# A change to a kernel

A Trainium2 kernel in Tile for eight cores. Each change is traced through the code before it is run; then its result is given, and at the end why.

## The inputs

From the reference program:

~~~python
D_MODEL = 1024
BATCH = 1
SEQ = 128
DEPTH = 2
DEC_BATCH = 1
DEC_SEQ = 256
PAST_LEN = 128
GRID_W = 64
MIX_WIDTH = D_MODEL
A_WIDTH = MIX_WIDTH // 2
A_HEADS = 4
A_V_DIM = A_WIDTH // A_HEADS
A_QK_DIM = A_V_DIM // 2
B_WIDTH = MIX_WIDTH // 4
C_WIDTH = MIX_WIDTH - A_WIDTH - B_WIDTH
C_GROUPS = 4
C_GROUP_DIM = C_WIDTH // C_GROUPS
CHUNK = 128
CONV_W = 3
D_FF = 4 * D_MODEL
Q_BLOCK = 128
ROPE_BASE = 10000.0
ROPE_AXIS_DIM = A_QK_DIM // 2
IN_WIDTH = 3 * A_WIDTH + 3 * B_WIDTH + 2 * C_WIDTH
EPS = 1e-6
kernel_name = 'hybrid_diffattn_conv_chunkmlp_prefix_dit'
_drawn_inputs = setup_float32
def setup_float32(seed: int = 0) -> dict:
    key = jax.random.key(0)
    ks = jax.random.split(key, 24)
    n = lambda k, s, sc: jax.random.normal(k, s, jnp.float32) * sc
    return {
        'x_prompt': n(ks[0], (BATCH, SEQ, D_MODEL), 1.0),
        'x_sample': n(ks[1], (DEC_BATCH, DEC_SEQ, D_MODEL), 1.0),
        'cache_k': n(ks[2], (DEC_BATCH, DEPTH, PAST_LEN, A_HEADS, 2 * A_QK_DIM), 1.0),
        'cache_v': n(ks[3], (DEC_BATCH, DEPTH, PAST_LEN, A_HEADS, A_V_DIM), 1.0),
        'c': n(ks[4], (DEC_BATCH, D_MODEL), 1.0),
        'c_ctx': n(ks[5], (D_MODEL,), 1.0),
        'w_mod': n(ks[6], (DEPTH, D_MODEL, 6 * D_MODEL), 0.5 * D_MODEL ** -0.5),
        'b_mod': n(ks[7], (DEPTH, 6 * D_MODEL), 0.02),
        'norm_mix': 1.0 + n(ks[8], (DEPTH, D_MODEL), 0.02),
        'norm_mlp': 1.0 + n(ks[9], (DEPTH, D_MODEL), 0.02),
        'w_in': n(ks[10], (DEPTH, D_MODEL, IN_WIDTH), D_MODEL ** -0.5),
        'lam_q1': n(ks[11], (DEPTH, A_QK_DIM), 0.1),
        'lam_k1': n(ks[12], (DEPTH, A_QK_DIM), 0.1),
        'lam_q2': n(ks[13], (DEPTH, A_QK_DIM), 0.1),
        'lam_k2': n(ks[14], (DEPTH, A_QK_DIM), 0.1),
        'subln': 1.0 + n(ks[15], (DEPTH, A_V_DIM), 0.02),
        'conv_w': n(ks[16], (DEPTH, CONV_W, B_WIDTH), CONV_W ** -0.5),
        'conv_b': n(ks[17], (DEPTH, B_WIDTH), 0.02),
        'w_s': n(ks[18], (DEPTH, C_GROUPS, CHUNK, CHUNK), CHUNK ** -0.5),
        'b_s': 1.0 + n(ks[19], (DEPTH, C_GROUPS, CHUNK), 0.02),
        'w_out': n(ks[20], (DEPTH, MIX_WIDTH, D_MODEL), MIX_WIDTH ** -0.5),
        'w_up': n(ks[21], (DEPTH, D_MODEL, D_FF), D_MODEL ** -0.5),
        'w_down': n(ks[22], (DEPTH, D_FF, D_MODEL), D_FF ** -0.5),
        'norm_final': 1.0 + n(ks[23], (D_MODEL,), 0.02),
    }
def setup_float32(seed=0):
    import zlib
    import numpy as np
    out = dict(_drawn_inputs(seed))
    spreads = {}
    factors = {'norm_mix': 2.843,
     'norm_mlp': 4.576,
     'lam_q1': 6.32,
     'lam_k1': 6.1,
     'lam_q2': 7.442,
     'lam_k2': 8.0,
     'subln': 64.0,
     'conv_b': 24.869,
     'b_s': 25.344,
     'norm_final': 8.447,
     'cache_k': 8.0,
     'cache_v': 8.0}
    for name, (base, spread) in spreads.items():
        noise = np.random.default_rng([zlib.crc32(name.encode()), seed]).standard_normal(out[name].shape)
        drawn = base * np.exp(spread * noise) if base else spread * noise
        out[name] = __import__('jax').numpy.asarray(drawn.astype(out[name].dtype))
    for name, factor in factors.items():
        out[name] = (out[name] * factor).astype(out[name].dtype)
    return out
def setup_inputs():
    return {k: jnp.asarray(v).astype(jnp.bfloat16) for k, v in setup_float32(0).items()}
~~~

## The kernel

This version passes the check below.

~~~python
import heapq
import math
from contextlib import ExitStack
import ml_dtypes
import numpy as np
from concourse import bass, mybir
BF = mybir.dt.bfloat16
F32 = mybir.dt.float32
AF = mybir.ActivationFunctionType
OP = mybir.AluOpType
AX = mybir.AxisListType
ET = mybir.EngineType
G = [list(range(8))]
D = 1024
EPS = 1e-6
OFF = -200.0
def input_shard_spec():
    ax = ("core_a", "core_b", "hbm")
    return {
        "x_prompt": (None, None, ax),
        "x_sample": (None, None, ax),
        "w_out": (None, None, ax),
        "w_up": (None, None, ax),
        "w_down": (None, ax, None),
        "norm_mix": (None, ax),
        "norm_mlp": (None, ax),
        "norm_final": (ax,),
    }
def _tables():
    ident = np.eye(128, dtype=np.float32)
    perm = np.zeros((128, 128), np.float32)
    for m in range(128):
        perm[m ^ 16, m] = 1.0
    s = np.arange(256)
    row, col = s // 64, s % 64
    inv = 10000.0 ** (-np.arange(0, 32, 2, dtype=np.float64) / 32)
    cos = np.zeros((128, 256), np.float32)
    sin = np.zeros((128, 256), np.float32)
    for ch in range(128):
        c = ch % 64
        pos = row if c < 32 else col
        i = c % 32
        ang = pos * inv[i % 16]
        cos[ch] = np.cos(ang)
        sin[ch] = -np.sin(ang) if i < 16 else np.sin(ang)
    hot = np.zeros((128, 128), np.float32)
    hot[0, :64] = 1.0
    hot[1, 64:] = 1.0
    small = np.zeros((128, 16), np.float32)
    for n, c0 in ((3, 0), (4, 3)):
        for h in range(2):
            for T in range(n):
                for m in range(2):
                    small[h * 2 * n + T * 2 + m, c0 + T] = 1.0
    for i in range(128):
        small[i, 7 + (1 - i % 2)] = OFF
    bf = np.concatenate([perm, hot], axis=1).astype(ml_dtypes.bfloat16)
    f = np.ascontiguousarray(np.concatenate([cos, sin, perm, small], axis=1))
    return ident.astype(ml_dtypes.bfloat16), bf, f
def kernel(tc, ins, outs):
    with ExitStack() as es:
        _body(tc, tc.nc, ins, outs, es)
def _body(tc, nc, ins, outs, es):
    lam_init = [0.8 - 0.6 * math.exp(-0.3 * d) for d in range(2)]
    cst = es.enter_context(tc.sbuf_pool(name="cst", bufs=1))
    wts = es.enter_context(tc.sbuf_pool(name="wts", bufs=1))
    per = es.enter_context(tc.sbuf_pool(name="per", bufs=1))
    tmp = es.enter_context(tc.sbuf_pool(name="tmp", bufs=1))
    psp = es.enter_context(tc.psum_pool(name="psp", bufs=8))
    es.enter_context(tc.manual_schedule(engines={ET.PE, ET.Activation, ET.DVE, ET.SP}))
    def psum(shape, name, dt=F32):
        return psp.tile(shape, dt, name=name, tag="ps")
    last_pe = [None]
    def mm(out, lhsT, rhs, start=True, stop=True):
        last_pe[0] = nc.tensor.matmul(out, lhsT, rhs, start=start, stop=stop)
    def tr(out, in_, idn):
        last_pe[0] = nc.tensor.transpose(out, in_, idn)
    nc.scalar.preload_act_table_set("natural_log_exp_and_others")
    t_ident, t_bf, t_f = _tables()
    d_ident = nc.inline_tensor(t_ident)
    d_bf = nc.inline_tensor(t_bf)
    d_f = nc.inline_tensor(t_f)
    rowsA = cst.tile([20, 128], BF, name="rowsA")
    rowsB = cst.tile([23, 128], BF, name="rowsB")
    idt = cst.tile([128, 128], BF, name="idt")
    tab = cst.tile([128, 256], BF, name="tab")
    tabf = cst.tile([128, 656], F32, name="tabf")
    ident = idt[:]
    perm = tab[:, 0:128]
    hot = tab[0:2, 128:256]
    cosT, sinT, permf = tabf[:, 0:256], tabf[:, 256:512], tabf[:, 512:640]
    xin = cst.tile([128, 3, 128], BF, name="xin")
    wmodA = wts.tile([128, 2, 8, 128], BF, name="wmodA")
    wmodB = [wts.tile([128, 8, 512], BF, name="wmodB0"), wts.tile([128, 8, 768], BF, name="wmodB1")]
    win = [wts.tile([128, 3, 8, 128], BF, name=f"win{l}") for l in range(2)]
    wo = [wts.tile([128, 8, 128], BF, name=f"wo{l}") for l in range(2)]
    wup = [wts.tile([128, 8, 512], BF, name=f"wup{l}") for l in range(2)]
    wdn = [wts.tile([128, 4, 1024], BF, name=f"wdn{l}") for l in range(2)]
    wsn = cst.tile([128, 2, 2, 128], BF, name="wsn")
    bsr = cst.tile([2, 2, 128], BF, name="bsr")
    ck = cst.tile([128, 2, 128], BF, name="ck")
    cv = cst.tile([128, 2, 128], BF, name="cv")
    lamr = cst.tile([1, 4, 128], BF, name="lamr")
    nc.scalar.dma_start(out=rowsA[0:8, :], in_=ins["c_ctx"][:].rearrange("(k p) -> k p", p=128))
    nc.scalar.dma_start(out=rowsA[8:16, :], in_=ins["c"][0, :].rearrange("(k p) -> k p", p=128))
    nc.scalar.dma_start(out=idt[:], in_=d_ident[:, :])
    nc.scalar.dma_start(out=rowsA[18:20, :], in_=ins["norm_mix"][:, :])
    nc.scalar.dma_start(out=xin[:, 1:3, :], in_=ins["x_sample"][0].rearrange("(b p) d -> p b d", p=128))
    nc.scalar.dma_start(out=xin[:, 0, :], in_=ins["x_prompt"][0, :, :])
    pid = nc.sync.partition_id()
    pv = nc.vector.partition_id()
    sel = (pv + 2) // 8 + pv // 4
    bview = ins["b_mod"]
    def brow(out, l, lo, n, w):
        nc.sync.dma_start(
            out=out.unsqueeze(1),
            in_=bview[l, lo:].rearrange("(c a p) -> a c p", a=w, p=128)[:, bass.ds(pid, 1), :],
        )
    nc.sync.dma_start(
        out=rowsA[16:18, :].unsqueeze(1),
        in_=bview[0, 0:2048].rearrange("(s r p) -> s r p", s=2, r=8)[:, bass.ds(pid, 1), :],
    )
    srcA = ins["w_mod"][0, :, 0:2048].rearrange("(k p) (s r j) -> p s k r j", p=128, s=2, r=8)
    for s in (1, 0):
        nc.sync.dma_start(out=wmodA[:, s, :, :].unsqueeze(2), in_=srcA[:, s, :, bass.ds(pid, 1), :])
    tq = [
        pid + 8 * (pid // 4) + 4 * ((pid + 2) // 8),
        pid + 4 + 6 * (pid // 4),
        pid + 8 + 4 * (pid // 4) + 2 * ((pid + 2) // 8),
    ]
    tq = [nc.s_assert_within(v, 0, 21) for v in tq]
    def load_win(l, T, gate):
        src = ins["w_in"][l].rearrange("(k p) (c j) -> p k c j", p=128, j=128)
        return [
            nc.sync.dma_start(out=win[l][:, T, k : k + 4, :].unsqueeze(2), in_=src[:, k : k + 4, bass.ds(tq[T], 1), :])
            for k in (0, 4)
        ]
    for T in range(3):
        src = ins["w_in"][0].rearrange("(k p) (c j) -> p k c j", p=128, j=128)
        nc.sync.dma_start(out=win[0][:, T, :, :].unsqueeze(2), in_=src[:, :, bass.ds(tq[T], 1), :])
    def loads():
        nonl = []
        src = ins["w_mod"][0, :, :].rearrange("(k p) (c j) -> p k c j", p=128, j=512)
        for k in (0, 4):
            yield lambda k=k: nc.sync.dma_start(
                out=wmodB[0][:, k : k + 4, :].unsqueeze(2), in_=src[:, k : k + 4, bass.ds(pid + 4, 1), :]
            ), 1.6
        yield lambda: nc.sync.dma_start(out=tabf[:], in_=d_f[:, :]), 1.0
        yield lambda: nc.sync.dma_start(out=tab[:], in_=d_bf[:, :]), 0.2
        yield lambda: brow(rowsB[0:4, :], 0, 2048, 4, 4), 0.1
        yield lambda: brow(rowsB[4:10, :], 1, 0, 6, 6), 0.1
        yield lambda: nc.sync.dma_start(out=rowsB[10:12, :], in_=ins["norm_mlp"][:, :]), 0.1
        yield lambda: nc.sync.dma_start(out=rowsB[12:13, :], in_=ins["norm_final"][:].unsqueeze(0)), 0.1
        yield lambda: nc.sync.dma_start(
            out=rowsB[13:19, :].unsqueeze(1),
            in_=ins["conv_w"][:, :, :].flatten().rearrange("(a h c) -> a h c", h=2, c=128)[:, bass.ds(pid % 2, 1), :],
        ), 0.1
        yield lambda: nc.sync.dma_start(
            out=rowsB[19:21, :].unsqueeze(1),
            in_=ins["conv_b"][:, :].rearrange("a (h c) -> a h c", h=2)[:, bass.ds(pid % 2, 1), :],
        ), 0.1
        yield lambda: nc.sync.dma_start(out=rowsB[21:23, :], in_=ins["subln"][:, :]), 0.1
        yield lambda: nc.sync.dma_start(
            out=ck[:].unsqueeze(2),
            in_=ins["cache_k"][0].rearrange("l t h c -> t l h c")[:, :, bass.ds(pid % 4, 1), :],
        ), 0.4
        yield lambda: nc.sync.dma_start(
            out=cv[:].unsqueeze(2),
            in_=ins["cache_v"][0].rearrange("l t h c -> t l h c")[:, :, bass.ds(pid % 4, 1), :],
        ), 0.4
        for l in range(2):
            yield lambda l=l: nc.sync.dma_start(
                out=wsn[:, l, :, :].unsqueeze(1),
                in_=ins["w_s"][l].rearrange("(h g) p q -> p h g q", h=2)[:, bass.ds(pid % 2, 1), :, :],
            ), 0.4
        yield lambda: nc.sync.dma_start(
            out=bsr[:].unsqueeze(2),
            in_=ins["b_s"][:, :, :].rearrange("l (h g) p -> g l h p", h=2)[:, :, bass.ds(pid % 2, 1), :],
        ), 0.1
        for i, n in enumerate(("lam_q1", "lam_k1", "lam_q2", "lam_k2")):
            yield lambda i=i, n=n: nc.sync.dma_start(out=lamr[:, i, :], in_=ins[n][:, :].flatten().unsqueeze(0)), 0.1
        yield None, 0.0
        for l in range(2):
            if l == 1:
                src1 = ins["w_mod"][1].rearrange("(k p) (c j) -> p k c j", p=128, j=768)
                for k in range(0, 8, 2):
                    yield lambda k=k: nc.sync.dma_start(
                        out=wmodB[1][:, k : k + 2, :].unsqueeze(2), in_=src1[:, k : k + 2, bass.ds(pid, 1), :]
                    ), 1.2
                srci = ins["w_in"][1].rearrange("(k p) (c j) -> p k c j", p=128, j=128)
                for T in range(3):
                    for k in (0, 4):
                        yield lambda T=T, k=k: nc.sync.dma_start(
                            out=win[1][:, T, k : k + 4, :].unsqueeze(2), in_=srci[:, k : k + 4, bass.ds(tq[T], 1), :]
                        ), 0.73
            wos = ins["w_out"][l].rearrange("(k p) j -> p k j", p=128)
            for k in (0, 4):
                yield lambda l=l, k=k, wos=wos: nc.sync.dma_start(out=wo[l][:, k : k + 4, :], in_=wos[:, k : k + 4, :]), 0.73
            ups = ins["w_up"][l].rearrange("(k p) j -> p k j", p=128)
            for i in range(4):
                yield lambda l=l, i=i, ups=ups: nc.sync.dma_start(
                    out=wup[l][:, 2 * i : 2 * i + 2, :], in_=ups[:, 2 * i : 2 * i + 2, :]
                ), 0.8
            dns = ins["w_down"][l].rearrange("(f p) j -> p f j", p=128)
            for i in range(4):
                yield lambda l=l, i=i, dns=dns: nc.sync.dma_start(out=wdn[l][:, i, :], in_=dns[:, i, :]), 0.8
    def weights():
        gated = False
        for fn, dt in loads():
            if fn is None:
                gated = True
                continue
            d = fn()
            if gated:
                tc.add_manual_dep(
                    d.ins, last_pe[0].ins.name,
                    mybir.DependencyInfo(mybir.DependencyClass.Sync, mybir.DependencyReason.DATA), reason="pace",
                )
                yield 0.0, 1.5 * dt
            else:
                yield 0.0, 0.05
    ones = cst.tile([128, 128], BF, name="ones")
    onesf = cst.tile([8, 128], F32, name="onesf")
    epsc = cst.tile([128, 1], F32, name="epsc")
    nc.vector.memset(ones[:], 1.0)
    nc.vector.memset(onesf[:], 1.0)
    nc.vector.memset(epsc[:], EPS)
    ubP = [per.tile([128, 130], BF, name=f"ubP{l}") for l in range(2)]
    ubS = [per.tile([128, 258], BF, name=f"ubS{l}") for l in range(2)]
    for l in range(2):
        for u, w in ((ubP[l], 130), (ubS[l], 258)):
            nc.vector.memset(u[:, 0:1], 0.0)
            nc.vector.memset(u[:, w - 1 : w], 0.0)
    colA = cst.tile([128, 20], F32, name="colA")
    pt = psum([128, 20], "pt", BF)
    tr(pt[:], rowsA[:], ident[0:20, 0:20])
    nc.vector.tensor_copy(colA[:], pt[:])
    cc8 = colA[:, 0:16]
    th = cst.tile([128, 16], F32, name="th")
    ex = cst.tile([128, 16], F32, name="ex")
    csil = cst.tile([128, 8, 4], BF, name="csil")
    csf = cst.tile([128, 16], F32, name="csf")
    num = cst.tile([128, 16], F32, name="num")
    nc.scalar.activation(th[:], cc8, AF.Abs)
    nc.scalar.activation(ex[:], th[:], AF.Exp, scale=-1.0)
    nc.vector.tensor_scalar(out=num[:], in0=cc8, scalar1=0.0, scalar2=None, op0=OP.is_ge)
    nc.vector.tensor_tensor(out=num[:], in0=num[:], in1=ex[:], op=OP.max)
    nc.vector.tensor_tensor(out=num[:], in0=num[:], in1=cc8, op=OP.mult)
    nc.vector.tensor_scalar(out=ex[:], in0=ex[:], scalar1=1.0, scalar2=None, op0=OP.add)
    nc.vector.reciprocal(ex[:], ex[:])
    nc.vector.tensor_tensor(out=csf[:], in0=num[:], in1=ex[:], op=OP.mult)
    def hilo(dst, src, a):
        nc.vector.tensor_copy(dst[0], src)
        nc.vector.tensor_tensor(out=dst[1], in0=src, in1=dst[0], op=OP.subtract)
    hilo(
        [csil[:, :, 0:2].rearrange("p k m -> p m k"), csil[:, :, 2:4].rearrange("p k m -> p m k")],
        csf[:].rearrange("p (m k) -> p m k", m=2), 2,
    )
    def add_pair(out, ps, bias):
        n = out.shape[1]
        lo = tmp.tile([128, 6, 2], F32, name="plo", bufs=2)
        nc.vector.tensor_copy(lo[:, 0:n, :], ps[:, :, 2:4])
        nc.vector.tensor_tensor(out=out, in0=ps[:, :, 0:2], in1=lo[:, 0:n, :], op=OP.add)
        if bias is not None:
            nc.vector.tensor_tensor(out=out, in0=out, in1=bias.unsqueeze(2).to_broadcast([128, n, 2]), op=OP.add)
    xres = [None] * 3
    xps = psum([128, 3, 128], "xps", BF)
    for t in range(3):
        tr(xps[:, t, :], xin[:, t, :], ident)
    x0 = per.tile([128, 3, 128], F32, name="x0")
    nc.vector.tensor_copy(x0[:], xps[:])
    for t in range(3):
        xres[t] = x0[:, t, :]
    pmA = psum([128, 2, 4], "pmA")
    for s in (1, 0):
        for k in range(8):
            mm(pmA[:, s, :], wmodA[:, s, k, :], csil[:, k, :], start=(k == 0), stop=(k == 7))
    modA = cst.tile([128, 2, 2], F32, name="modA")
    add_pair(modA[:], pmA[:], colA[:, 16:18])
    A1 = [cst.tile([128, 2], F32, name=f"A1_{l}") for l in range(2)]
    A2 = [cst.tile([128, 2], F32, name=f"A2_{l}") for l in range(2)]
    nc.vector.tensor_scalar(
        out=A1[0][:], in0=modA[:, 1, :], scalar1=1.0, scalar2=colA[:, 18:19], op0=OP.add, op1=OP.mult
    )
    def bcast(t, dst, src, sems=1):
        pass
    def sumsq(t, x):
        sq = tmp.tile([128, 128], BF, name=f"sq{t}", bufs=1)
        nc.scalar.activation(sq[:], x, AF.Square)
        pss = psum([1, 128], "pss")
        mm(pss[:], ones[:, 0:1], sq[:])
        ssr = tmp.tile([1, 128], F32, name=f"ssr{t}", bufs=2)
        nc.scalar.activation(ssr[:], pss[:], AF.Copy)
        return ssr
    def gather_norm(t, pay, ssr, w, name, tag, bufs):
        xall = tmp.tile([128, 8, w], BF, name=name, tag=tag, bufs=bufs)
        ssall = tmp.tile([8, 128], F32, name=f"ssall{t}", bufs=2)
        with tc.collective(replica_groups=G, shared_outs=[xall[:], ssall[:]], sems=2, stream=f"s{t}") as cc:
            i0 = cc.remote_dma_broadcast_einops(xall[:], pay[:], remote_sem=cc.sems[0], repeat="R p f -> S p R f")
            i1 = cc.remote_dma_broadcast_einops(ssall[:], ssr[:], remote_sem=cc.sems[1], repeat="R p f -> S (R p) f")
            cc.wait_inc(cc.sems[0], i0, acquire=[xall[:]])
            cc.wait_inc(cc.sems[1], i1, acquire=[ssall[:]])
        return xall, ssall
    def gather(stream, dst, src):
        with tc.collective(replica_groups=G, shared_outs=[dst], sems=1, stream=stream) as cc:
            i0 = cc.remote_dma_broadcast_einops(dst, src, remote_sem=cc.sems[0], repeat="R p f -> S p R f")
            cc.wait_inc(cc.sems[0], i0, acquire=[dst])
    s0p = cst.tile([128, 4], BF, name="s0p")
    sall = {}
    for l in range(2):
        for kind in ("in", "up"):
            sall[l, kind] = cst.tile([128, 8, 4], BF, name=f"sall{l}{kind}")
    xa = [None] * 3
    ss0 = {}
    for i, t in enumerate((1, 2, 0)):
        m = min(t, 1)
        A = A1[0][:, m : m + 1]
        pay = tmp.tile([128, 256], BF, name=f"pay0_{t}")
        nc.vector.tensor_scalar(out=pay[:, 0:128], in0=xres[t], scalar1=A, scalar2=None, op0=OP.mult)
        nc.vector.scalar_tensor_tensor(
            out=pay[:, 128:256], in0=xres[t], scalar=A, in1=pay[:, 0:128], op0=OP.mult, op1=OP.subtract
        )
        ssr = sumsq(t, xres[t])
        xa[t] = gather_norm(t, pay, ssr, 256, f"xalw{t}", f"recv{t}", 1)
        if i == 0:
            hilo([s0p[:, 0:2], s0p[:, 2:4]], modA[:, 0, :], 2)
            gather("mv", sall[0, "in"][:], s0p[:])
    modv = [cst.tile([128, 6, 2], F32, name=f"modv{l}") for l in range(2)]
    gA2 = [cst.tile([128, 2], F32, name=f"gA2_{l}") for l in range(2)]
    gA1 = cst.tile([128, 2], F32, name="gA1")
    gfin = cst.tile([128, 2], F32, name="gfin")
    colB = cst.tile([128, 23], F32, name="colB")
    modp = [cst.tile([128, 4, 2], F32, name="modp0"), cst.tile([128, 6, 2], F32, name="modp1")]
    modg = [cst.tile([128, 8, 8], F32, name="modg0"), cst.tile([128, 8, 12], F32, name="modg1")]
    def mod_send(l):
        n = 4 if l == 0 else 6
        pm = psum([128, 6, 4], "pmB")
        for j in range(n):
            for k in range(8):
                mm(pm[:, j, :], wmodB[l][:, k, j * 128 : j * 128 + 128], csil[:, k, :], start=(k == 0), stop=(k == 7))
        b0 = 0 if l == 0 else 4
        add_pair(modp[l][:], pm[:, 0:n, :], colB[:, b0 : b0 + n])
        gather("mv", modg[l][:], modp[l][:].rearrange("p a b -> p (a b)"))
    def mod_recv(l):
        n, s0 = (4, 2) if l == 0 else (6, 0)
        v = modg[l][:].rearrange("p r (j m) -> p (r j) m", m=2).rearrange("p (s q) m -> p s q m", q=8)
        nc.vector.tensor_copy(modv[l][:, s0:6, :].unsqueeze(2), v[:, :, bass.ds(pv, 1), :])
        nc.vector.tensor_scalar(
            out=A2[l][:], in0=modv[l][:, 4, :], scalar1=1.0, scalar2=colB[:, 10 + l : 11 + l], op0=OP.add, op1=OP.mult
        )
        nc.vector.tensor_tensor(out=gA2[l][:], in0=modv[l][:, 2, :], in1=A2[l][:], op=OP.mult)
        if l == 1:
            nc.vector.tensor_scalar(
                out=A1[1][:], in0=modv[1][:, 1, :], scalar1=1.0, scalar2=colA[:, 19:20], op0=OP.add, op1=OP.mult
            )
            nc.vector.tensor_tensor(out=gA1[:], in0=modv[0][:, 5, :], in1=A1[1][:], op=OP.mult)
            nc.vector.tensor_scalar(
                out=gfin[:], in0=modv[1][:, 5, :], scalar1=colB[:, 12:13], scalar2=None, op0=OP.mult
            )
            hilo([sall[1, "in"][:, :, 0:2], sall[1, "in"][:, :, 2:4]], v[:, 0, :, :], 2)
        hilo([sall[l, "up"][:, :, 0:2], sall[l, "up"][:, :, 2:4]], v[:, 3 - s0, :, :], 2)
    brows = {}
    def bias_rows(l, kind):
        n = 3 if kind == "in" else 4
        c0 = 0 if kind == "in" else 3
        pb = psum([128, 4, 4], "pb")
        for T in range(n):
            for k in range(8):
                w = win[l][:, T, k, :] if kind == "in" else wup[l][:, k, T * 128 : T * 128 + 128]
                mm(pb[:, T, :], w, sall[l, kind][:, k, :], start=(k == 0), stop=(k == 7))
        bc = tmp.tile([128, 4, 2], F32, name="bc", bufs=2)
        add_pair(bc[:, 0:n, :], pb[:, 0:n, :], None)
        b2 = tmp.tile([128, 2, 2 * n], BF, name=f"b2{kind}", bufs=2)
        hilo([b2[:, 0, :], b2[:, 1, :]], bc[:, 0:n, :].rearrange("p a b -> p (a b)"), 2)
        yield 0.9, 0.6
        pb2 = psum([4 * n, 128], "pb2", BF)
        tr(pb2[:], b2[:].rearrange("p a b -> p (a b)"), ident)
        lh = cst.tile([4 * n, n, 128], BF, name=f"lh{l}{kind}")
        nc.vector.tensor_tensor(
            out=lh[:], in0=pb2[:].unsqueeze(1).to_broadcast([4 * n, n, 128]),
            in1=tabf[0 : 4 * n, 640 + c0 : 640 + c0 + n].unsqueeze(2).to_broadcast([4 * n, n, 128]), op=OP.mult,
        )
        brows[l, kind] = lh
        yield 0.1, 0.1
    diag = [cst.tile([128, 3, 128], BF, name=f"diag{l}") for l in range(2)]
    wsT = [cst.tile([128, 2, 128], BF, name=f"wsT{l}") for l in range(2)]
    ckT = cst.tile([128, 2, 128], BF, name="ckT")
    subc = cst.tile([128, 2], F32, name="subc")
    nl = cst.tile([128, 2], F32, name="nl")
    def consts():
        pb = psum([128, 23], "ptB", BF)
        tr(pb[:], rowsB[:], ident[0:23, 0:23])
        nc.vector.tensor_copy(colB[:], pb[:])
        yield 0.1, 0.2
        pk = psum([128, 2, 128], "pk", BF)
        for l in range(2):
            tr(pk[:, l, :], ck[:, l, :], ident)
        nc.vector.tensor_copy(ckT[:], pk[:])
        yield 0.1, 0.2
        pw = psum([128, 2, 2, 128], "pw", BF)
        for l in range(2):
            for g in range(2):
                tr(pw[:, l, g, :], wsn[:, l, g, :], ident)
        for l in range(2):
            nc.vector.tensor_copy(wsT[l][:], pw[:, l, :, :])
        yield 0.1, 0.2
        for l in range(2):
            for j in range(3):
                c0 = 13 + l * 3 + j
                nc.scalar.activation(diag[l][:, j, :], ident, AF.Copy, scale=colB[:, c0 : c0 + 1])
            nc.vector.tensor_scalar(
                out=subc[:, l : l + 1], in0=colB[:, 21 + l : 22 + l], scalar1=1.0 - lam_init[l], scalar2=None, op0=OP.mult
            )
        lm = cst.tile([1, 2, 128], F32, name="lm")
        nc.vector.tensor_tensor(out=lm[:], in0=lamr[:, 0:4:2, :], in1=lamr[:, 1:4:2, :], op=OP.mult)
        ls = cst.tile([1, 4], F32, name="ls")
        nc.vector.reduce_sum(ls[:], lm[:].rearrange("o a (l d) -> o (a l) d", l=2), axis=AX.X)
        le = cst.tile([1, 4], F32, name="le")
        nc.scalar.activation(le[:], ls[:], AF.Exp)
        ld = cst.tile([1, 2], F32, name="ld")
        nc.vector.tensor_tensor(out=ld[:], in0=le[:, 2:4], in1=le[:, 0:2], op=OP.subtract)
        yield 0.0, 1.0
        pl = psum([128, 2], "pl")
        mm(pl[:], onesf[0:1, :], ld[:])
        for l in range(2):
            nc.vector.tensor_scalar(out=nl[:, l : l + 1], in0=pl[:, l : l + 1], scalar1=-lam_init[l], scalar2=None, op0=OP.add)
        yield 0.1, 0.1
    ready = {}
    def prep0():
        yield from bias_rows(0, "in")
        ready["in", 0] = True
    def prep0b():
        mod_send(0)
        yield 1.0, 3.0
        mod_recv(0)
        ready["mod", 0] = True
        yield 0.0, 0.5
    def prep0c():
        while not ready.get(("mod", 0)):
            yield "wait"
        yield from bias_rows(0, "up")
        ready["up", 0] = True
    def prep1():
        mod_send(1)
        yield 1.5, 3.0
        mod_recv(1)
        ready["mod", 1] = True
        yield 0.0, 0.5
        yield from bias_rows(1, "in")
        ready["in", 1] = True
    def prep1b():
        while not ready.get(("mod", 1)):
            yield "wait"
        yield from bias_rows(1, "up")
        ready["up", 1] = True
    NC = 0.075
    XG = 2.3
    kvst = {}
    shared = [[None] * 3 for _ in range(2)]
    def norm_scale(t, m, ssall, n):
        pr = psum([128, 128], "pr")
        mm(pr[:], onesf[:], ssall[:])
        lnt = tmp.tile([128, 128], F32, name=f"lnt{t}")
        nc.scalar.activation(lnt[:], pr[:], AF.Ln, bias=epsc[:], scale=1.0 / D)
        rs = tmp.tile([128, 128], F32, name=f"rs{t}", bufs=2)
        nc.scalar.activation(rs[:], lnt[:], AF.Exp, scale=-0.5)
        sg = tmp.tile([n, 128], BF, name=f"sg{t}{n}")
        nc.scalar.activation(sg[:], lnt[0:n, :], AF.Exp, scale=0.5, bias=tabf[0:n, 647 + m : 648 + m])
        return rs, sg
    def residual(t, l, which, ps, g, gA, Anext, x, xA, name, w=None):
        pay = tmp.tile([128, 128], BF, name=f"pay{t}", bufs=2)
        nc.vector.scalar_tensor_tensor(out=pay[:], in0=ps, scalar=gA, in1=xA, op0=OP.mult, op1=OP.add)
        xn = per.tile([128, 128], F32, name=name)
        nc.vector.scalar_tensor_tensor(out=xn[:], in0=ps, scalar=g, in1=x, op0=OP.mult, op1=OP.add)
        return pay, xn[:]
    def times(t, x, A):
        xA = tmp.tile([128, 128], F32, name=f"xA{t}", bufs=1)
        nc.vector.tensor_scalar(out=xA[:], in0=x, scalar1=A, scalar2=None, op0=OP.mult)
        return xA[:]
    def stream(t):
        m = min(t, 1)
        x = xres[t]
        xall, ssall = xa[t]
        for l in range(2):
            while not ready.get(("in", l)):
                yield "wait"
            ps = psum([128, 3, 128], "psin")
            for T in range(3):
                fine = l == 0 and T < 2
                for k in range(8):
                    mm(ps[:, T, :], win[l][:, T, k, :], xall[:, k, 0:128], start=(T == 0 and k == 0), stop=False)
                    if fine:
                        mm(ps[:, T, :], win[l][:, T, k, :], xall[:, k, 128:256], start=False, stop=False)
                if T == 0:
                    rs, sg = norm_scale(t, m, ssall, 12)
            for T in range(3):
                mm(ps[:, T, :], brows[l, "in"][:, T, :], sg[:], start=False, stop=(T == 2))
            qkv = tmp.tile([128, 3, 128], BF, name=f"qkv{t}", bufs=2)
            if l == 0:
                qkf = tmp.tile([128, 2, 128], F32, name=f"qkf{t}")
                nc.vector.tensor_tensor(
                    out=qkf[:], in0=ps[:, 0:2, :], in1=rs[:].unsqueeze(1).to_broadcast([128, 2, 128]), op=OP.mult
                )
                nc.vector.tensor_tensor(out=qkv[:, 2, :], in0=ps[:, 2, :], in1=rs[:], op=OP.mult)
                qk0 = qkf
            else:
                nc.vector.tensor_tensor(
                    out=qkv[:], in0=ps[:], in1=rs[:].unsqueeze(1).to_broadcast([128, 3, 128]), op=OP.mult
                )
                qk0 = qkv
            yield (47 if l == 0 else 31) * NC, 0.7
            ub = (ubS if t else ubP)[l]
            uo = 1 + max(t - 1, 0) * 128
            kv = tmp.tile([128, 2, 128], BF, name=f"kv{t}", bufs=2)
            if t:
                o = (t - 1) * 128
                pp = psum([128, 2, 128], "pperm")
                mm(pp[:], permf if l == 0 else perm, qk0[:, 0:2, :])
            pv_ = psum([128, 128], "pvt", BF)
            tr(pv_[:], qkv[:, 2, :], ident)
            nc.scalar.activation(kv[:, 1, :], pv_[:], AF.Copy)
            if t:
                m1 = tmp.tile([128, 2, 128], F32, name=f"m1{t}")
                m2 = tmp.tile([128, 2, 128], F32, name=f"m2{t}")
                qk = tmp.tile([128, 2, 128], BF, name=f"qk{t}", bufs=2)
                nc.vector.tensor_tensor(
                    out=m1[:], in0=qk0[:, 0:2, :], in1=cosT[:, o : o + 128].unsqueeze(1).to_broadcast([128, 2, 128]),
                    op=OP.mult,
                )
                nc.vector.tensor_tensor(
                    out=m2[:], in0=pp[:], in1=sinT[:, o : o + 128].unsqueeze(1).to_broadcast([128, 2, 128]), op=OP.mult
                )
                nc.vector.tensor_tensor(out=qk[:], in0=m1[:], in1=m2[:], op=OP.add)
                q, kk = [qk[:, 0, :]], qk[:, 1, :]
                if l == 0:
                    ql = tmp.tile([128, 128], BF, name=f"ql{t}")
                    nc.vector.tensor_tensor(out=m1[:, 0, :], in0=m1[:, 0, :], in1=m2[:, 0, :], op=OP.add)
                    nc.vector.tensor_tensor(out=ql[:], in0=m1[:, 0, :], in1=q[0], op=OP.subtract)
                    q.append(ql[:])
            else:
                q, kk = [qk0[:, 0, :]], qk0[:, 1, :]
            nc.vector.tensor_tensor(out=ub[:, uo : uo + 128], in0=qk0[:, 1, :], in1=qkv[:, 2, :], op=OP.mult)
            shared[l][t] = (kk, kv[:, 1, :])
            if t == 0:
                pkt = psum([128, 128], "pkt", F32 if l == 0 else BF)
                if l == 0:
                    mm(pkt[:], kk, idf[:])
                else:
                    tr(pkt[:], kk, ident)
                nc.scalar.activation(kv[:, 0, :], pkt[:], AF.Copy)
                kvall = per.tile([128, 8, 256], BF, name=f"kvall{l}")
                gather("kv", kvall[:], kv[:].rearrange("p a b -> p (a b)"))
                kvst[l] = kvall
            yield 0.4, (1.3 if t else 0.3)
            if t:
                while shared[l][1] is None or shared[l][2] is None:
                    yield "wait"
                blocks = [(ckT[:, l, :], cv[:, l, :]), shared[l][1], shared[l][2]]
            else:
                blocks = [shared[l][0]]
            nb = len(blocks)
            pss = [psum([128, nb, 128], f"psc{c}") for c in range(2)]
            for c in range(2):
                r = slice(c * 64, c * 64 + 64)
                for b, (kb, _) in enumerate(blocks):
                    for i, qi in enumerate(q):
                        mm(pss[c][:, b, :], qi[r], kb[r], start=(i == 0), stop=(i == len(q) - 1))
            nm = tmp.tile([128, 2], F32, name=f"nm{t}", bufs=2)
            p = tmp.tile([128, 2, nb * 128], BF, name=f"p{t}")
            sm = tmp.tile([128, 2], F32, name=f"sm{t}", bufs=2)
            for c in range(2):
                s2 = pss[c][:].rearrange("p b k -> p (b k)")
                nc.vector.reduce_max(nm[:, c : c + 1], s2, axis=AX.X)
                nc.vector.tensor_scalar(
                    out=nm[:, c : c + 1], in0=nm[:, c : c + 1], scalar1=-0.125, scalar2=None, op0=OP.mult
                )
                nc.scalar.activation(
                    p[:, c, :], s2, AF.Exp, bias=nm[:, c : c + 1], scale=0.125, accum_out=sm[:, c : c + 1]
                )
            res = tmp.tile([128, 3, 128], BF, name=f"res{t}")
            pcm = psum([128, 2, 128], "pcm")
            for j in range(3):
                mm(pcm[:, 0, :], diag[l][:, j, :], ub[:, uo - 1 + j : uo + 127 + j], start=(j == 0), stop=(j == 2))
            mm(pcm[:, 1, :], hot, bsr[:, l, :], start=True, stop=False)
            for g in range(2):
                mm(pcm[g * 64 : g * 64 + 64, 1, :], kv[:, 1, g * 64 : g * 64 + 64], wsT[l][:, g, :], start=False, stop=True)
            rc = tmp.tile([128, 2], F32, name=f"rc{t}", bufs=2)
            dg = tmp.tile([128, 2, 128], BF, name=f"dg{t}")
            nc.vector.scalar_tensor_tensor(
                out=res[:, 1, :], in0=pcm[:, 0, :], scalar=colB[:, 19 + l : 20 + l], in1=qk0[:, 0, :], op0=OP.add, op1=OP.mult
            )
            nc.vector.reciprocal(rc[:, 0:1], sm[:, 0:1])
            nc.vector.tensor_scalar(out=dg[:, 0, :], in0=ident, scalar1=rc[:, 0:1], scalar2=None, op0=OP.mult)
            nc.vector.tensor_tensor(out=res[:, 2, :], in0=pcm[:, 1, :], in1=qk0[:, 0, :], op=OP.mult)
            nc.vector.reciprocal(rc[:, 1:2], sm[:, 1:2])
            nc.vector.tensor_scalar(
                out=dg[:, 1, :], in0=ident, scalar1=rc[:, 1:2], scalar2=nl[:, l : l + 1], op0=OP.mult, op1=OP.mult
            )
            yield (2 * nb * len(q) + 6) * NC, (2.2 if t else 1.4)
            pa = psum([128, nb, 128], "pa")
            for b in range(nb):
                for c in range(2):
                    mm(pa[:, b, :], p[:, c, b * 128 : b * 128 + 128], dg[:, c, :], start=(c == 0), stop=(c == 1))
            aT = tmp.tile([128, nb, 128], BF, name=f"aT{t}")
            nc.scalar.activation(aT[:], pa[:], AF.Copy)
            yield 2 * nb * NC, 0.6
            po = psum([128, 128], "po")
            for b, (_, vb) in enumerate(blocks):
                mm(po[:], vb, aT[:, b, :], start=(b == 0), stop=(b == nb - 1))
            sq = tmp.tile([128, 128], BF, name=f"osq{t}")
            nc.scalar.activation(sq[:], po[:], AF.Square)
            yield nb * NC, 0.4
            pn = psum([128, 128], "pn")
            mm(pn[:], ones[:], sq[:])
            lnt = tmp.tile([128, 128], F32, name=f"lno{t}")
            nc.scalar.activation(lnt[:], pn[:], AF.Ln, bias=epsc[:], scale=1.0 / 128)
            ro = tmp.tile([128, 128], F32, name=f"ro{t}")
            nc.scalar.activation(ro[:], lnt[:], AF.Exp, scale=-0.5)
            nc.vector.scalar_tensor_tensor(
                out=res[:, 0, :], in0=po[:], scalar=subc[:, l : l + 1], in1=ro[:], op0=OP.mult, op1=OP.mult
            )
            mine = tmp.tile([128, 128], BF, name=f"mine{t}", bufs=2)
            nc.vector.tensor_copy(mine[:].unsqueeze(1), res[:, bass.ds(sel, 1), :])
            mall = tmp.tile([128, 8, 128], BF, name=f"mall{t}")
            gather(f"s{t}", mall[:], mine[:])
            while not ready.get(("mod", l)):
                yield "wait"
            xA = times(t, x, A2[l][:, m : m + 1])
            yield NC, 1.2 + XG
            pw = psum([128, 128], "pwo")
            for k in range(8):
                mm(pw[:], wo[l][:, k, :], mall[:, k, :], start=(k == 0), stop=(k == 7))
            pay, x = residual(
                t, l, 0, pw[:], modv[l][:, 2, m : m + 1], gA2[l][:, m : m + 1], None, x, xA, f"xa{l}_{t}"
            )
            yield 8 * NC, 0.9
            ssr = sumsq(t, x)
            xall, ssall = gather_norm(t, pay, ssr, 128, f"xall{t}", f"xall{t}", 2)
            yield NC, XG - 0.4
            while not ready.get(("up", l)):
                yield "wait"
            pu = [psum([128, 2, 128], f"pu{h}") for h in range(2)]
            a1 = tmp.tile([128, 4, 128], BF, name=f"a1{t}")
            a2 = tmp.tile([128, 4, 128], BF, name=f"a2{t}")
            for f in range(4):
                for k in range(8):
                    mm(pu[f // 2][:, f % 2, :], wup[l][:, k, f * 128 : f * 128 + 128], xall[:, k, :], start=(f % 2 == 0 and k == 0), stop=False)
                if f == 0:
                    rs, sg = norm_scale(t, m, ssall, 16)
                if f == 1:
                    for g in range(2):
                        mm(pu[0][:, g, :], brows[l, "up"][:, g, :], sg[:], start=False, stop=(g == 1))
                    nc.scalar.activation(a1[:, 0:2, :], pu[0][:], AF.Relu)
                    nc.vector.tensor_tensor(out=a2[:, 0:2, :], in0=a1[:, 0:2, :], in1=a1[:, 0:2, :], op=OP.mult)
            for f in (2, 3):
                mm(pu[1][:, f - 2, :], brows[l, "up"][:, f, :], sg[:], start=False, stop=(f == 3))
            nc.scalar.activation(a1[:, 2, :], pu[1][:, 0, :], AF.Relu)
            nc.vector.tensor_scalar(out=a1[:, 3, :], in0=pu[1][:, 1, :], scalar1=0.0, scalar2=None, op0=OP.max)
            nc.vector.tensor_tensor(out=a2[:, 2:4, :], in0=a1[:, 2:4, :], in1=a1[:, 2:4, :], op=OP.mult)
            rs2 = tmp.tile([128, 128], F32, name=f"rs2{t}")
            nc.vector.tensor_tensor(out=rs2[:], in0=rs[:], in1=rs[:], op=OP.mult)
            Anext = A1[1][:, m : m + 1] if l == 0 else colB[:, 12:13]
            yield 40 * NC, 0.6
            part = tmp.tile([128, 8, 128], BF, name=f"part{t}")
            pd = [psum([128, 4, 128], f"pd{h}") for h in range(2)]
            for k in range(8):
                for f in range(4):
                    mm(
                        pd[k // 4][:, k % 4, :], wdn[l][:, f, k * 128 : k * 128 + 128], a2[:, f, :],
                        start=(f == 0), stop=(f == 3),
                    )
                if k == 3:
                    nc.scalar.activation(part[:, 0:4, :], pd[0][:], AF.Copy)
                if k == 5:
                    nc.scalar.activation(part[:, 4:6, :], pd[1][:, 0:2, :], AF.Copy)
            nc.vector.tensor_copy(part[:, 6:8, :], pd[1][:, 2:4, :])
            recv = tmp.tile([128, 8, 128], BF, name=f"recv{t}", tag=f"recv{t}")
            with tc.collective(replica_groups=G, shared_outs=[recv[:]], sems=1, stream=f"s{t}") as cc:
                i0 = cc.remote_dma_broadcast_einops(recv[:], part[:], remote_sem=cc.sems[0], rearrange="R p S f -> S p R f")
                cc.wait_inc(cc.sems[0], i0, acquire=[recv[:]])
            while l == 0 and not ready.get(("mod", 1)):
                yield "wait"
            xA = times(t, x, Anext)
            yield 32 * NC, 0.6 + XG + 0.3
            pr = psum([128, 128], "prs")
            for k in range(8):
                mm(pr[:], ident, recv[:, k, :], start=(k == 0), stop=(k == 7))
            t1 = tmp.tile([128, 128], F32, name=f"t1{t}")
            nc.vector.tensor_tensor(out=t1[:], in0=pr[:], in1=rs2[:], op=OP.mult)
            gA = gA1 if l == 0 else gfin
            pay, x = residual(
                t, l, 1, t1[:], modv[l][:, 5, m : m + 1], gA[:, m : m + 1], None, x, xA, f"xb{l}_{t}"
            )
            yield 8 * NC, 1.0
            if l == 0:
                ssr = sumsq(t, x)
                xall, ssall = gather_norm(t, pay, ssr, 128, f"xall{t}", f"xall{t}", 2)
                yield NC, XG - 0.4
        py = psum([128, 128], "py", BF)
        tr(py[:], pay[:], ident)
        yt = tmp.tile([128, 128], BF, name=f"yt{t}")
        nc.vector.tensor_copy(yt[:], py[:])
        ssr = sumsq(t, x)
        yall, ssall = gather_norm(t, yt, ssr, 128, f"yall{t}", f"mall{t}", 1)
        yield 2 * NC, XG
        pr = psum([128, 1], "prf")
        mm(pr[:], ssall[:], onesf[:, 0:1])
        ln1 = tmp.tile([128, 1], F32, name=f"ln1{t}")
        nc.scalar.activation(ln1[:], pr[:], AF.Ln, bias=epsc[:], scale=1.0 / D)
        rs1 = tmp.tile([128, 1], F32, name=f"rs1{t}")
        nc.scalar.activation(rs1[:], ln1[:], AF.Exp, scale=-0.5)
        yo = tmp.tile([128, 1024], BF, name=f"yo{t}", tag=f"part{t}")
        nc.vector.tensor_scalar(
            out=yo[:], in0=yall[:].rearrange("p a b -> p (a b)"), scalar1=rs1[:], scalar2=None, op0=OP.mult
        )
        if t == 0:
            nc.sync.dma_start(out=outs[0][0, :, :], in_=yo[:])
        else:
            nc.sync.dma_start(out=outs[1][0, (t - 1) * 128 : t * 128, :], in_=yo[:])
        yield 0.1, 0.1
    def kvout(l):
        while l not in kvst:
            yield "wait"
        nc.sync.dma_start(out=outs[2][0, l, :, :, :], in_=kvst[l][:, 0:4, 0:128])
        nc.sync.dma_start(out=outs[3][0, l, :, :, :], in_=kvst[l][:, 0:4, 128:256])
        yield 0.0, 0.1
    idf = cst.tile([128, 128], F32, name="idf")
    nc.vector.tensor_copy(idf[:], ident)
    T0 = 12.0
    gens = [
        (0.0, weights()),
        (T0 + 1.0, prep0()),
        (T0 + 1.6, consts()),
        (T0 + 1.5, stream(1)),
        (T0 + 2.5, stream(2)),
        (T0 + 3.5, stream(0)),
        (T0 + 6.0, prep0b()),
        (T0 + 18.0, prep0c()),
        (T0 + 30.0, prep1()),
        (T0 + 48.0, prep1b()),
        (T0 + 62.0, kvout(0)),
        (T0 + 62.1, kvout(1)),
    ]
    heap = [(s, i, g) for i, (s, g) in enumerate(gens)]
    heapq.heapify(heap)
    now = 0.0
    while heap:
        r, i, g = heapq.heappop(heap)
        try:
            y = next(g)
        except StopIteration:
            continue
        if y == "wait":
            heapq.heappush(heap, ((heap[0][0] if heap else r) + 1e-3, i, g))
            continue
        pe, lat = y
        now = max(now, r) + pe if pe else max(now, r)
        heapq.heappush(heap, ((now if pe else r) + lat, i, g))
~~~

## The check

Each version is built for the chip and then run in the instruction-level simulator with its race detector on. The run must end, and the outputs must be finite and agree with the reference within bounds. A version can fail by a data race, a semaphore race, a deadlock, NaN or inf, wrong values, a read of memory that it has not written, or a refusal by the build. The simulator fills memory that was never written with NaN and refuses most reads of bytes that still belong to an earlier tile. Tile gives a tile its slot at its first write; tiles of one tag take their slots in the order in which the code first writes them, while other ready work may be reordered; a deadlock over slots is found when the kernel is built. The race detector takes semaphore waits and drains, with what follows from them, as order. Queue order serves between TensorE's matmuls and transposes, except in the row-tile case below; on another engine it does not order a compute instruction's write after an earlier compute instruction's read, whatever the distance. It also counts as data races, when nothing orders them, two engines on one PSUM bank and 32-partition quadrant, reads included; two matmuls from different row tiles of one tiling mode into one bank and quadrant; and two Pool instructions in which different Q7 cores both read or both write the same 16 partitions, the cores being counted from each operand's start partition. A wait on an engine's compute instruction covers its earlier compute instructions. Most reads of SBUF or PSUM bytes last written under another tensor's name are refused, padding included.

## Change 1, to the kernel above

~~~diff
--- before.py
+++ after.py
@@ -90,7 +90,7 @@
     hot = tab[0:2, 128:256]
     cosT, sinT, permf = tabf[:, 0:256], tabf[:, 256:512], tabf[:, 512:640]
     xin = cst.tile([128, 3, 128], BF, name="xin")
-    wmodA = wts.tile([128, 2, 8, 128], BF, name="wmodA")
+    wmodA = wts.tile([128, 8, 256], BF, name="wmodA")
     wmodB = [wts.tile([128, 8, 512], BF, name="wmodB0"), wts.tile([128, 8, 768], BF, name="wmodB1")]
     win = [wts.tile([128, 3, 8, 128], BF, name=f"win{l}") for l in range(2)]
     wo = [wts.tile([128, 8, 128], BF, name=f"wo{l}") for l in range(2)]
@@ -114,15 +114,11 @@
     def brow(out, l, lo, n, w):
         nc.sync.dma_start(
             out=out.unsqueeze(1),
-            in_=bview[l, lo:].rearrange("(c a p) -> a c p", a=w, p=128)[:, bass.ds(pid, 1), :],
+            in_=bview[l, lo : lo + 1024 * w].rearrange("(c a p) -> a c p", a=w, p=128)[:, bass.ds(pid, 1), :],
         )
-    nc.sync.dma_start(
-        out=rowsA[16:18, :].unsqueeze(1),
-        in_=bview[0, 0:2048].rearrange("(s r p) -> s r p", s=2, r=8)[:, bass.ds(pid, 1), :],
-    )
-    srcA = ins["w_mod"][0, :, 0:2048].rearrange("(k p) (s r j) -> p s k r j", p=128, s=2, r=8)
-    for s in (1, 0):
-        nc.sync.dma_start(out=wmodA[:, s, :, :].unsqueeze(2), in_=srcA[:, s, :, bass.ds(pid, 1), :])
+    brow(rowsA[16:18, :], 0, 0, 2, 2)
+    srcA = ins["w_mod"][0].rearrange("(k p) (c j) -> p k c j", p=128, j=256)
+    nc.sync.dma_start(out=wmodA[:].unsqueeze(2), in_=srcA[:, :, bass.ds(pid, 1), :])
     tq = [
         pid + 8 * (pid // 4) + 4 * ((pid + 2) // 8),
         pid + 4 + 6 * (pid // 4),
@@ -234,21 +230,16 @@
     colA = cst.tile([128, 20], F32, name="colA")
     pt = psum([128, 20], "pt", BF)
     tr(pt[:], rowsA[:], ident[0:20, 0:20])
-    nc.vector.tensor_copy(colA[:], pt[:])
     cc8 = colA[:, 0:16]
-    th = cst.tile([128, 16], F32, name="th")
     ex = cst.tile([128, 16], F32, name="ex")
     csil = cst.tile([128, 8, 4], BF, name="csil")
     csf = cst.tile([128, 16], F32, name="csf")
-    num = cst.tile([128, 16], F32, name="num")
-    nc.scalar.activation(th[:], cc8, AF.Abs)
-    nc.scalar.activation(ex[:], th[:], AF.Exp, scale=-1.0)
-    nc.vector.tensor_scalar(out=num[:], in0=cc8, scalar1=0.0, scalar2=None, op0=OP.is_ge)
-    nc.vector.tensor_tensor(out=num[:], in0=num[:], in1=ex[:], op=OP.max)
-    nc.vector.tensor_tensor(out=num[:], in0=num[:], in1=cc8, op=OP.mult)
+    nc.vector.tensor_scalar(out=ex[:], in0=pt[:, 0:16], scalar1=-1.0, scalar2=80.0, op0=OP.mult, op1=OP.min)
+    nc.scalar.activation(ex[:], ex[:], AF.Exp)
+    nc.vector.tensor_copy(colA[:], pt[:])
     nc.vector.tensor_scalar(out=ex[:], in0=ex[:], scalar1=1.0, scalar2=None, op0=OP.add)
     nc.vector.reciprocal(ex[:], ex[:])
-    nc.vector.tensor_tensor(out=csf[:], in0=num[:], in1=ex[:], op=OP.mult)
+    nc.vector.tensor_tensor(out=csf[:], in0=cc8, in1=ex[:], op=OP.mult)
     def hilo(dst, src, a):
         nc.vector.tensor_copy(dst[0], src)
         nc.vector.tensor_tensor(out=dst[1], in0=src, in1=dst[0], op=OP.subtract)
@@ -263,6 +254,27 @@
         nc.vector.tensor_tensor(out=out, in0=ps[:, :, 0:2], in1=lo[:, 0:n, :], op=OP.add)
         if bias is not None:
             nc.vector.tensor_tensor(out=out, in0=out, in1=bias.unsqueeze(2).to_broadcast([128, n, 2]), op=OP.add)
+    pmA = psum([128, 2, 4], "pmA")
+    for g in range(2):
+        for k in range(8):
+            mm(pmA[:, g, :], wmodA[:, k, g * 128 : g * 128 + 128], csil[:, k, :], start=(k == 0), stop=(k == 7))
+    modA = cst.tile([128, 2, 2], F32, name="modA")
+    add_pair(modA[:], pmA[:], colA[:, 16:18])
+    def gather(stream, dst, src):
+        with tc.collective(replica_groups=G, shared_outs=[dst], sems=1, stream=stream) as cc:
+            i0 = cc.remote_dma_broadcast_einops(dst, src, remote_sem=cc.sems[0], repeat="R p f -> S p R f")
+            cc.wait_inc(cc.sems[0], i0, acquire=[dst])
+    modgA = cst.tile([128, 8, 4], F32, name="modgA")
+    gather("mv", modgA[:], modA[:].rearrange("p a b -> p (a b)"))
+    vA = modgA[:].rearrange("p r (j m) -> p (r j) m", m=2).rearrange("p (s q) m -> p s q m", q=8)
+    def sumsq(t, x):
+        sq = tmp.tile([128, 128], BF, name=f"sq{t}", bufs=1)
+        nc.scalar.activation(sq[:], x, AF.Square)
+        pss = psum([1, 128], "pss")
+        mm(pss[:], ones[:, 0:1], sq[:])
+        ssr = tmp.tile([1, 128], F32, name=f"ssr{t}", bufs=2)
+        nc.scalar.activation(ssr[:], pss[:], AF.Copy)
+        return ssr
     xres = [None] * 3
     xps = psum([128, 3, 128], "xps", BF)
     for t in range(3):
@@ -271,27 +283,13 @@
     nc.vector.tensor_copy(x0[:], xps[:])
     for t in range(3):
         xres[t] = x0[:, t, :]
-    pmA = psum([128, 2, 4], "pmA")
-    for s in (1, 0):
-        for k in range(8):
-            mm(pmA[:, s, :], wmodA[:, s, k, :], csil[:, k, :], start=(k == 0), stop=(k == 7))
-    modA = cst.tile([128, 2, 2], F32, name="modA")
-    add_pair(modA[:], pmA[:], colA[:, 16:18])
+    ss0 = [sumsq(t, xres[t]) for t in range(3)]
     A1 = [cst.tile([128, 2], F32, name=f"A1_{l}") for l in range(2)]
     A2 = [cst.tile([128, 2], F32, name=f"A2_{l}") for l in range(2)]
     nc.vector.tensor_scalar(
-        out=A1[0][:], in0=modA[:, 1, :], scalar1=1.0, scalar2=colA[:, 18:19], op0=OP.add, op1=OP.mult
+        out=A1[0][:].unsqueeze(1), in0=vA[:, 1, bass.ds(pv, 1), :], scalar1=1.0, scalar2=colA[:, 18:19],
+        op0=OP.add, op1=OP.mult,
     )
-    def bcast(t, dst, src, sems=1):
-        pass
-    def sumsq(t, x):
-        sq = tmp.tile([128, 128], BF, name=f"sq{t}", bufs=1)
-        nc.scalar.activation(sq[:], x, AF.Square)
-        pss = psum([1, 128], "pss")
-        mm(pss[:], ones[:, 0:1], sq[:])
-        ssr = tmp.tile([1, 128], F32, name=f"ssr{t}", bufs=2)
-        nc.scalar.activation(ssr[:], pss[:], AF.Copy)
-        return ssr
     def gather_norm(t, pay, ssr, w, name, tag, bufs):
         xall = tmp.tile([128, 8, w], BF, name=name, tag=tag, bufs=bufs)
         ssall = tmp.tile([8, 128], F32, name=f"ssall{t}", bufs=2)
@@ -301,18 +299,12 @@
             cc.wait_inc(cc.sems[0], i0, acquire=[xall[:]])
             cc.wait_inc(cc.sems[1], i1, acquire=[ssall[:]])
         return xall, ssall
-    def gather(stream, dst, src):
-        with tc.collective(replica_groups=G, shared_outs=[dst], sems=1, stream=stream) as cc:
-            i0 = cc.remote_dma_broadcast_einops(dst, src, remote_sem=cc.sems[0], repeat="R p f -> S p R f")
-            cc.wait_inc(cc.sems[0], i0, acquire=[dst])
-    s0p = cst.tile([128, 4], BF, name="s0p")
     sall = {}
     for l in range(2):
         for kind in ("in", "up"):
             sall[l, kind] = cst.tile([128, 8, 4], BF, name=f"sall{l}{kind}")
     xa = [None] * 3
-    ss0 = {}
-    for i, t in enumerate((1, 2, 0)):
+    for t in (1, 2, 0):
         m = min(t, 1)
         A = A1[0][:, m : m + 1]
         pay = tmp.tile([128, 256], BF, name=f"pay0_{t}")
@@ -320,11 +312,8 @@
         nc.vector.scalar_tensor_tensor(
             out=pay[:, 128:256], in0=xres[t], scalar=A, in1=pay[:, 0:128], op0=OP.mult, op1=OP.subtract
         )
-        ssr = sumsq(t, xres[t])
-        xa[t] = gather_norm(t, pay, ssr, 256, f"xalw{t}", f"recv{t}", 1)
-        if i == 0:
-            hilo([s0p[:, 0:2], s0p[:, 2:4]], modA[:, 0, :], 2)
-            gather("mv", sall[0, "in"][:], s0p[:])
+        xa[t] = gather_norm(t, pay, ss0[t], 256, f"xalw{t}", f"recv{t}", 1)
+    hilo([sall[0, "in"][:, :, 0:2], sall[0, "in"][:, :, 2:4]], vA[:, 0, :, :], 2)
     modv = [cst.tile([128, 6, 2], F32, name=f"modv{l}") for l in range(2)]
     gA2 = [cst.tile([128, 2], F32, name=f"gA2_{l}") for l in range(2)]
     gA1 = cst.tile([128, 2], F32, name="gA1")
@@ -726,18 +715,18 @@
         yield 0.0, 0.1
     idf = cst.tile([128, 128], F32, name="idf")
     nc.vector.tensor_copy(idf[:], ident)
-    T0 = 12.0
+    T0 = 9.0
     gens = [
         (0.0, weights()),
         (T0 + 1.0, prep0()),
-        (T0 + 1.6, consts()),
-        (T0 + 1.5, stream(1)),
-        (T0 + 2.5, stream(2)),
-        (T0 + 3.5, stream(0)),
-        (T0 + 6.0, prep0b()),
-        (T0 + 18.0, prep0c()),
-        (T0 + 30.0, prep1()),
-        (T0 + 48.0, prep1b()),
+        (T0 + 1.6, stream(1)),
+        (T0 + 3.0, stream(2)),
+        (T0 + 4.4, stream(0)),
+        (T0 + 9.0, consts()),
+        (T0 + 10.0, prep0b()),
+        (T0 + 20.0, prep0c()),
+        (T0 + 34.0, prep1()),
+        (T0 + 50.0, prep1b()),
         (T0 + 62.0, kvout(0)),
         (T0 + 62.1, kvout(1)),
     ]
@@ -754,5 +743,6 @@
             heapq.heappush(heap, ((heap[0][0] if heap else r) + 1e-3, i, g))
             continue
         pe, lat = y
+        print("STEP", i, round(max(now, r), 2), last_pe[0].ins.name)
         now = max(now, r) + pe if pe else max(now, r)
         heapq.heappush(heap, ((now if pe else r) + lat, i, g))
~~~

### Trace

1. Hunks in order.
- `wmodA` goes from [128,2,8,128] to [128,8,256]; bytes are unchanged (4096 per partition).
- `brow` gets a bounded source slice; `rowsA[16:18]` is filled through it; `wmodA` comes in one DMA on SP.
- The SiLU front end: `th`, `num` and the Abs go; `ex` is built from PSUM `pt` on DVE, Exp on ACT in place, and `colA` is copied afterwards.
- `pmA`, `modA`, `gather` and `sumsq` move up. New `modgA` [128,8,4] F32 in `cst`, gathered on stream "mv"; view `vA`.
- `ss0` holds the three `sumsq` results early; `A1[0]` comes from `vA` at `bass.ds(pv, 1)`.
- `bcast`, `s0p` and its gather go; `sall[0,"in"]` is written by `hilo` from `vA`.
- `T0` is 9.0; generators are reordered; `consts()` moves from T0+1.6 to T0+9.0, `prep0b` to T0+10, others are shifted.
- A `print` is added to the step loop.

2. Do column chunks and biases match? `w_mod[0]` has 6144 columns, so `c` is 24 and core r takes columns 256r to 256r+255, i.e. 128-chunks 2r and 2r+1. `brow(rowsA[16:18, :], 0, 0, 2, 2)` slices 0:2048 as c=8, a=2, giving rows 2r and 2r+1. The other calls slice 2048:6144 and 0:6144, the same elements as before. `modgA` viewed as (r j) gives chunk 2r+j; (s q) with q=8 puts chunks 0-7 at s=0 (shift) and 8-15 at s=1 (scale). Core 0: r=0,j=0 is shift block 0. Core 4: chunk 8 is scale block 0. Core 7: chunks 14 and 15 are scale blocks 6 and 7. `vA[:, 1, bass.ds(pv, 1), :]` is the core's own scale. Closed.

3. SiLU. `ex` = min(-x, 80), Exp of it, plus 1, reciprocal, times x: x/(1+e^-x). e^80 is about 5.5e34, finite in fp32. DVE may read bf16 from PSUM at element alignment (the Trainium skill's PSUM page). ACT touches only SBUF `ex`, so `pt`'s bank is read by DVE alone after the transpose. `cc8` is used only after `nc.vector.tensor_copy(colA[:], pt[:])`. Values are right.

4. Could the early block wait in a circle? DVE order: `ex`, `colA`, `csil`, `modA`, `x0`, then `A1[0]`, which waits on the "mv" gather. That gather needs only `modA`, already before it. PE: `pt`, `pmA`, `xps`, three `pss`. ACT: Exp, then three Square/Copy pairs fed by `x0`. PSUM tiles of tag "ps" here number six out of eight. No cycle. `ssr{t}` has a tag per t, so holding three costs no slot contention.

5. `sall[0,"in"]` shape: `vA[:, 0, :, :]` is [128,8,2] and the destinations `[:, :, 0:2]` and `[:, :, 2:4]` are the same, hi then lo. `prep0` is started afterwards, so its `bias_rows(0, "in")` reads written bytes. `num`, `th`, `s0p`, `bcast` have no remaining printed user.

6. The reorder of `gens`: code is emitted in heap order, so each constant's write must be emitted before a stream's read. Initial times: prep0 10.0, stream1 10.6, stream2 12.0, stream0 13.4, consts 18.0, prep0b 19.0. `weights` has 20 ungated loads 0.05 apart, then gated ones; it has `pe` 0 and only its own r moves, so it never pushes `now` beyond its r.

7. Heap by hand, first trips.
- prep0 at 10.0: `yield 0.9, 0.6`; now 10.9, back at 11.5.
- stream1 at 10.6: `ready` lacks ("in",0), so it waits to 11.501.
- prep0 at 11.5: now 11.6, back at 11.7. stream1 waits twice more, to 11.591 then 11.701. prep0 at 11.7 sets ready.
- stream1 at 11.701: first stage, 47*0.075 = 3.525; now 15.226, back at 15.926.
- stream2 at 12.0: now 18.751, back at 19.451.
- stream0 at 13.4: now 22.276, back at 22.976.

8. Middle trips.
- stream1 at 15.926: second stage, `yield 0.4, (1.3 if t else 0.3)`; now 22.676, back at 23.976.
- consts at 18.0: writes `colB`; `yield 0.1, 0.2`; now 22.776, back at 22.976.
- prep0b at 19.0: `mod_send(0)` reads `colB`, already emitted; now 23.776, back at 26.776.
- stream2 at 19.451: second stage sets `shared[0][2]`; now 24.176, back at 25.476.
- stream0 and consts both near 22.976. With stream0 first: now 24.576, then consts emits `ckT`, now 24.676, back at 24.876. With consts first: now 24.276, back at 24.476.

9. Next pop among these: stream1 at 23.976, ahead of consts at 24.476 or 24.876. Does the `while shared[l][1] is None or shared[l][2] is None` loop hold it? Both were set, at 15.926 and 19.451, so it falls through. `ckT` is emitted, so the scores are sound. The stage then issues
`mm(pcm[:, 0, :], diag[l][:, j, :], ub[:, uo - 1 + j : uo + 127 + j], ...)`
with l=0. `diag[0]` is written only in the fourth stage of `consts()`: `nc.scalar.activation(diag[l][:, j, :], ident, AF.Copy, ...)`. That stage has not been emitted.

10. Same stage, other operands: `wsT[l][:, g, :]` comes from consts' third stage, also not emitted; `nl[:, l : l + 1]` comes from the last stage, later still. So one pass of stream1 reads three never-written constants. No `ready` flag guards `consts`; the streams test only ("in",l), ("mod",l) and ("up",l).

11. Can Tile's dependency tracking rescue this? It traces in program order: a read ahead of its first write gives the later write a dependency on the read, not the reverse. PE, ACT and DVE are under `manual_schedule`, so emission order is theirs. In the old version consts began at T0+1.6, during stream1's wait for prep0, and its steps of 0.3 or so finished well before the third stage.

12. Remaining places. The `print` uses `last_pe[0].ins.name`, set long before by `tr(pt...)`; harmless. `prep0b` at 19.0 follows consts' first stage, so `colB` is fine. The last use, `subc`, comes in a later stage and depends on the same late consts.

13. Weighing: the new front end (chunk map, SiLU, gather) holds. The fault is certain, since emission order is fixed arithmetic: stream 1 reads `diag[0]`, `wsT[0]` and `nl` before anything writes them. Tile gives a slot at first write, so the build or the simulator should meet a read of unwritten memory first. The printed lines do not show which of the two reports it; the forecast is a read of never-written memory.

Verdict before the run: it reads memory that it has not written, or goes out of bounds (chance of passing: 4 in 100).

### Result

The version read memory that it had not written, or went out of bounds.

~~~text
concourse.bass_interp.WorkerFailure: Worker process crashed during simulation: 1 (exit code 1), 2 (exit code 1), 3 (exit code 1), 4 (exit code 1), 5 (exit code 1), 6 (exit code 1), 7 (exit code 1), 8 (exit code 1)
Worker 1 raised RuntimeError: Attempt to read data for sbuf tensor diag0_294 (id: 77) accessed memory that's uninitialized
(The other workers' errors are in this exception's `raised`, and on stderr.)
~~~

## Trying a fix

Step 9 found it, and step 10 the same slip for `wsT[0]` and `nl`: worker 1's `diag0_294` (id: 77) is `diag[0]`, read before `consts()` writes it. A flag set after `nl`, tested before the scores, orders all of them and keeps the changed start times.

~~~diff
--- before.py
+++ after.py
@@ -414,4 +414,5 @@
         for l in range(2):
             nc.vector.tensor_scalar(out=nl[:, l : l + 1], in0=pl[:, l : l + 1], scalar1=-lam_init[l], scalar2=None, op0=OP.add)
+        ready["consts"] = True
         yield 0.1, 0.1
     ready = {}
@@ -548,4 +549,6 @@
             else:
                 blocks = [shared[l][0]]
+            while not ready.get("consts"):
+                yield "wait"
             nb = len(blocks)
             pss = [psum([128, nb, 128], f"psc{c}") for c in range(2)]
~~~

Every stream now emits its scores, convolution and `dg` after all writes of `consts()`, which waits for no flag, so the generator loop cannot stall on it. No PSUM tile is live across the new wait, and no tile is added. `prep0b` at 19.0 still follows the `colB` write at 18.0. The remaining risk is a second fault that the stopped run hid, such as a race or a deadlock in the later, reordered stages; it looks small. Chance of passing: 88 in 100.

The patched version passed the check.

The run confirms that the wait puts the reads behind `consts()` and that no further fault shows; the patched version was not run on a chip. The patch cures the fault. It is somewhat coarse: every stream holds even its scores until `nl` is emitted, though stream 0's scores read no constant of `consts()`, so that overlap in emission goes. `colB` in `mod_send(0)` still rests on 18.0 before 19.0; a flag could guard it.

## Why change 1 failed

The rule comes from the code and the message: the kernel emits in heap order, and the simulator refuses most reads of SBUF that nothing has written, this matmul's among them. Before change 1, the start of `consts()` at T0 + 1.6 protected these lines.

A chip would be harmed: the matmul would take whatever bytes SBUF held as convolution weights, since the emitted program puts the write after the read.

The trace in hindsight. Steps 8 to 10 decided it. The count in step 6, "`weights` has 20 ungated loads", holds: `loads()` yields 2 for `wmodB[0]`, 2 tables, 2 `brow`, 5 row loads, 2 cache loads, 2 `wsn`, 1 `bsr` and 4 lambda rows before the gate. The message settles which tensor is met first; the unwritten `wsT[0]` and `nl` of step 10 are covered by the same wait in the patched version.

To carry over. When start times of hand-scheduled generators are changed, walk the emission order and check that each constant's writing stage is emitted before the first reading stage, or that a flag makes the reader wait.
